# A change to a kernel

A Trainium2 kernel in raw Bass. Each change is traced through the code before it is run; then its result is given, and at the end why.

## The inputs

From the reference program:

~~~python
D_MODEL = 1024
BATCH = 1
SEQ = 1024
DEPTH = 2
DEC_BATCH = 8
DEC_SEQ = 1
PAST_LEN = 4096
PAGE_SIZE = 128
N_META = 16
N_A_LAYERS = DEPTH // 2
N_B_LAYERS = DEPTH - N_A_LAYERS
HG_HEADS = 8
HG_KDIM = 128
HG_VDIM = D_MODEL // HG_HEADS
HG_FDIM = HG_HEADS * HG_KDIM
HG_CHUNK = 64
LB_FLOOR = 1e-30
MLA_HEADS = 8
KV_LORA = 256
Q_LORA = 384
NOPE_DIM = 128
ROPE_DIM = 64
V_DIM = 128
ROPE_THETA = 10000.0
ATTN_SCALE = (NOPE_DIM + ROPE_DIM) ** -0.5
Q_BLOCK = 128
MASK_VALUE = -1e30
D_FF = 4 * D_MODEL
EPS = 1e-6
kernel_name = "yoco_hgrn2_mla_decoder_step"
~~~

The reference program's inputs, by name, type and shape:

~~~text
x_prompt: float32 [1, 1024, 1024]
x_sample: float32 [8, 1, 1024]
state_hgrn: float32 [1, 8, 8, 128, 128]
cache_ckv: float32 [320, 128, 256]
cache_krope: float32 [320, 128, 64]
page_table: int32 [8, 32]
meta_tokens: float32 [16, 1024]
norm_mix: float32 [2, 1024]
norm_mlp: float32 [2, 1024]
norm_final: float32 [1024]
hg_wq: float32 [1, 1024, 1024]
hg_wf: float32 [1, 1024, 1024]
hg_wi: float32 [1, 1024, 1024]
hg_wg: float32 [1, 1024, 1024]
hg_gnorm: float32 [1, 1024]
hg_wo: float32 [1, 1024, 1024]
hg_lower_bounds: float32 [1, 1024]
norm_kv: float32 [1024]
w_dkv: float32 [1024, 256]
kv_norm: float32 [256]
w_kr: float32 [1024, 64]
w_uk: float32 [256, 8, 128]
w_uv: float32 [256, 8, 128]
w_dq: float32 [1, 1024, 384]
q_norm: float32 [1, 384]
w_uq: float32 [1, 384, 8, 192]
w_o: float32 [1, 1024, 1024]
w_up: float32 [2, 1024, 4096]
w_down: float32 [2, 4096, 1024]
~~~

## The kernel

This version passes the check below. Parts that the changes do not touch are left out, as marked.

~~~python
from contextlib import ExitStack
import numpy as np
import concourse.bass as bass
from concourse import mybir
F32 = mybir.dt.float32
F32R = mybir.dt.float32r
I32 = mybir.dt.int32
ALU = mybir.AluOpType
ACT = mybir.ActivationFunctionType
AX = mybir.AxisListType
P = 128
D = 1024
KD = D // P
# ... lines 14 to 16 left out
NB = 3
TC = 350
T = NB * TC
NT = -(-NTOK // P)
FULL = PROMPT // P
# ... lines 22 to 25 left out
KV, QL, NOPE, ROPE = 256, 384, 128, 64
KC, KQ = KV // P, QL // P
D_FF = 4 * D
# ... lines 29 to 65 left out
    k.h_at = -(-nc.sbuf_base // 32) * 32
# ... lines 67 to 75 left out
    k.rstd = sb("rstd", [P, T])
# ... lines 77 to 101 left out
    k.sq_ready = sem("sq_ready")
    k.sq_added = sem("sq_added")
    k.root_ready = sem("root_ready")
    k.rstd_ready = sem("rstd_ready")
    k.hi_ready = sem("hi_ready")
    k.x_ready = sem("x_ready")
# ... lines 108 to 125 left out
def split_blocks(k, pool, count, widths=(WB, WB), first=0, n0=None):
    nc, n0, per = k.nc, (k.n_w if n0 is None else n0) + first, len(widths)
    assert n0 % 2 == 0 and per % 2 == 0 and count % per == 0
    with pool.Fori(0, count // per) as i:
        for j, width in enumerate(widths):
# ... lines 131 to 133 left out
            raw, high, low = (w[:, slot, 0:width] for w in (k.w_raw, k.w_hi, k.w_lo))
# ... lines 135 to 137 left out
def split_block(k, pool, n, width):
    nc, slot = k.nc, n % 2
    raw, high, low = (w[:, slot, 0:width] for w in (k.w_raw, k.w_hi, k.w_lo))
# ... lines 141 to 150 left out
def split_scaled(k, pool, n, width, gain, count):
    nc, slot = k.nc, n % 2
    raw, high, low = (w[:, slot, 0:KD * width] for w in (k.w_raw, k.w_hi, k.w_lo))
# ... lines 154 to 178 left out
def w_parts(k, slot, width, at=0, m=P):
# ... lines 180 to 229 left out
        last = k.nc.tensor.matmul(k.G[:, g % 2, c, 0:TC], k.ones[:, :], total[:, c * TC:(c + 1) * TC],
                                  start=True, stop=True)
    last.then_inc(k.g_done, 1)
def load_tokens(k):
# ... lines 234 to 236 left out
    with ExitStack() as mem:
# ... lines 238 to 241 left out
        first, last, consts, ident_in, filled = (passing_sem(k, n) for n in (
            "x_first", "x_last", "consts", "ident_in", "filled"))
        pairs = [(t, min(t + 2, FULL)) for t in range(1, FULL, 2)]
# ... lines 245 to 344 left out
    at, out = 0, {}
# ... lines 346 to 350 left out
def hgrn(k, w_out):
# ... lines 352 to 369 left out
    with ExitStack() as mem:
# ... lines 371 to 393 left out
        total, root, sq = K, Q, qf
# ... lines 395 to 397 left out
        x_hi = sb("h_x_hi", [P, KD, T], F32R)
        x_lo_at = nc.sbuf_base
        x_lo = sb("h_x_lo", [P, KD, T], F32R)
# ... lines 401 to 429 left out
        with nc.Block() as block:
# ... lines 431 to 796 left out
            def _(dve):
# ... lines 798 to 813 left out
                raw, e, share, rest, floor = (lb[:, :, j] for j in range(5))
# ... lines 815 to 845 left out
                def join_gates(m, src):
                    at, n = where[2 * m]
                    pairs = src[:, 0:2 * n].rearrange("p (n two) -> p n two", two=2)
# ... lines 849 to 874 left out
                def rec(h, slot):
                    if 1 <= slot <= len(LEVELS):
# ... lines 877 to 888 left out
                        pairs = src[:, 0:2 * n2].rearrange("p (n two) -> p n two", two=2)
# ... lines 890 to 995 left out
                def low(n):
                    head = EARLY_HEADS[n] if n < n_early else HEADS - 1
                    src = o_head[:, :] if head >= HEADS - 2 else o_back[:, head, :]
                    dve.wait_ge(k.hi_ready, x_out0 + n + 1)
                    nc.vector.tensor_tensor(x_lo[:, head, :], src, x_hi[:, head, :],
                                            ALU.subtract).then_inc(k.x_ready, 1)
# ... lines 1002 to 1026 left out
def first_product(k, pe, n, g, slot, g_slot, x, x0, nk, width, norm=None, tiles=None):
# ... lines 1028 to 1032 left out
    for i, t in enumerate(tiles):
        if norm and i == nk - 1:
            norm()
        pe.wait_ge(k.x_ready, x0 + i + 1)
        last = products(k.nc, banks(k, g_slot), w_parts(k, slot, width), x, (t,), nk, tiles[0], tiles[-1])
    last.then_inc(k.g_done, 1)
    k.w_held = True
def block_product(k, pe, n, g, slot, g_slot, x, nk, width, at=(0,), m=P, own=False):
# ... lines 1041 to 1047 left out
        last = products(k.nc, outs, w, x, range(1, nk), nk)
# ... lines 1049 to 1057 left out
PAIRS = D_FF // (2 * P)
KH = KD // 2
OP_BYTES = KH * HALF * 4
PIECE = KH * P * 4
HALF_BYTES = HALF * 4
HALF_ROOM = -(-HALF_BYTES // 32) * 32
RINGS = 4
OPERANDS = {"P1": ("A11", "B11"), "P2": ("A12", "B21"), "P3": ("S4", "B22"), "P4": ("A22", "T4"),
# ... lines 1066 to 1073 stand in the diff
    return WEIGHTS if p else ("A11", "A12", "S2", "S3", "A22", "S1", "S4")
def in_steps(early, late, middle=(), last=(), first=()):
    out = list(first)
    for i in range(2 if first else 0, PAIRS + 1):
# ... lines 1078 to 1090 left out
PRODUCT = counted(*product_order())
# ... lines 1092 to 1104 left out
EXACT_X = counted(*[(x, j) for j in range(KH) for x in ("T1", "T2")], ("T4", 0), ("T4", 1), ("T4", 2), ("T3", 0),
                  ("T4", 3), ("T3", 1), ("T3", 2), ("T3", 3))
SQUARE = counted(*[(t, c) for t in range(KD) for c in range(2)])
D_GROUPS = D_FF // (2 * KH * P)
D_UNITS = KD // 2
D_SLOTS = 12
D_LEAD = 4
D_BANKS = ("b", "a0", "a1", "c")
SIDES_OF = {"P1": (0, 0), "P2": (0, 0), "P6": (0, 1), "P3": (0, 1), "P7": (1, 1), "P5": (1, 1), "P4": (1, 0)}
# ... lines 1114 to 1123 stand in the diff
DOWN = [x for g in range(D_GROUPS) for x in down_group(g)]
DOWN_AT = {x: n for n, x in enumerate(DOWN)}
# ... lines 1126 to 1163 stand in the diff
D_LOW = {x: len(LOW_X) + n for x, n in counted(*[x[1:] for _, x in D_DVE if x[0] == "low"]).items()}
D_HIGH = {x: len(HIGH_X) + n for x, n in counted(*[x for _, x in D_ACT]).items()}
D_LOADED = [16 * sum(len(RAW_OF[down_weight(m)]) for m in range(n % D_SLOTS, n + 1, D_SLOTS)) for n in range(len(DOWN))]
# ... lines 1167 to 1187 stand in the diff
        self.up, self.down = k.dram["w_up"][layer], k.dram["w_down"][layer]
        def sem(name):
            if layer == 0:
                k.mlp_sems[name] = k.lasting_sem("f_" + name)
            return k.mlp_sems[name]
        self.up_done, self.early_out, self.taken, self.quarter, self.squared = (
            sem(n) for n in ("up_done", "early_out", "taken", "quarter", "squared"))
        self.a_stored = [sem(f"a_stored{j}") for j in range(RINGS)]
        self.raw_in = {x: sem("raw_" + x) for x in ("A11", "A12", "A21", "A22")}
        self.summed, self.w_high, self.w_ready = sem("summed"), sem("w_high"), sem("w_ready")
        self.x_exact, self.x_high, self.x_low = sem("x_exact"), sem("x_high"), sem("x_low")
# ... lines 1199 to 1201 left out
        self.piece_in = [sem(f"piece_in{j}") for j in range(D_SLOTS)]
        self.operand_in = {x: sem("operand_" + x) for x in ("B11", "B12", "B21", "B22")}
        self.added = sem("added")
        self.w0, self.g0 = k.n_w, k.n_g
        self.sq_next, self.x_next = k.n_sq, k.n_x
# ... lines 1207 to 1209 left out
    def at(self, name, value):
        return value + self.layer * TOTALS[name]
    def place(self, first_at, later_at, tail_at, ua, x_hi, x_lo, g_before):
        k, nc, layer = self.k, self.k.nc, self.layer
        self.ua, self.x_hi, self.x_lo = ua, x_hi, x_lo
# ... lines 1215 to 1217 left out
        def at(name, shape, dt, offset):
            return nc.alloc_sbuf_tensor_at(f"{name}_{layer}", shape, dt, offset=offset)
# ... lines 1220 to 1231 left out
        tail = [tail_at + 2 * HALF_BYTES + n * PIECE for n in range(4)]
        raw, hi, lo = k.w_raw_at, k.w_hi_at, k.w_lo_at
        low_at = {"A11": raw, "A12": raw + PIECE, "S3": tail[0], "A22": tail[1], "S1": tail[3], "S2": hi, "S4": lo}
        high_at = {"A11": tail[2], "A12": lo + PIECE, "S2": hi + PIECE, "S1": hi + 2 * PIECE, "S3": raw + 2 * PIECE,
                   "A22": raw + 3 * PIECE, "S4": hi + 3 * PIECE}
        assert (3 + RINGS + 1) * HALF_ROOM + 6 * OP_BYTES <= 2 * X_BYTES and PIECE <= HALF_ROOM
        self.second_lo = {x: at(f"w{x}_lo_second", [P, KH, P], F32R, e_at + (3 + RINGS - 1 + n) * HALF_ROOM)
# ... lines 1239 to 1254 stand in the diff
        self.d_lo = [at(f"d_lo{n}", [P, KH, P], F32R, pair[1]) for n, pair in enumerate(pairs)]
        self.d_raw = [at(f"d_raw{n}", [P, KH, P], F32, pair[1]) for n, pair in enumerate(pairs)]
        self.total = k.rstd[:, 0:2 * HALF].rearrange("p (c n) -> p c n", c=2)
    def both(self, slot):
# ... lines 1259 to 1264 left out
    def residual(self, t):
        return self.k.h[:, t, :]
    def side(self, t, c):
        return self.k.h[:, t, c * HALF:(c + 1) * HALF]
    def gain(self, t):
        return self.k.g_mlp[:, self.layer, t:t + 1]
    def square(self, t):
        return self.ua[:, t % 2, :]
    def low_of(self, x, p):
        return self.second_lo[x] if p == 1 and x in self.second_lo else self.w_lo[p % 2][x]
    def product_done(self, n):
# ... lines 1276 to 1281 stand in the diff
        slot = "S3" if x == "A21" else x
        row, col = int(x[2]) - 1, 2 * p + int(x[1]) - 1
        src = self.up[:, col * P:(col + 1) * P].rearrange("(j two p) n -> p two j n", two=2, p=P)[:, row, :, :]
        sp.dma_start(self.w_raw[p % 2][slot][:, :, :], src).then_inc(self.raw_in[x], 16)
# ... lines 1286 to 1292 left out
    def store(self, sp, x, p):
# ... lines 1294 to 1296 left out
        sp.dma_start(self.k.kept_a[f, :, c * HALF:(c + 1) * HALF],
                     self.ring[(n - 1) % RINGS][:, :]).then_inc(self.a_stored[(n - 1) % RINGS], 16)
    def load_h(self, sp, t):
        sp.dma_start(self.k.h[:, t, :], self.k.kept_h[t]).then_inc(self.h_back[t], 16)
    def load_piece(self, sp, n):
        _, g, u = DOWN[n]
        for x, dst in zip(RAW_OF[down_weight(n)], (self.d_raw, self.d_spare)):
            row, col = int(x[2]) - 1, 2 * u + int(x[1]) - 1
            src = self.down[g * 2 * KH * P:(g + 1) * 2 * KH * P, col * P:(col + 1) * P].rearrange(
                "(j two p) n -> p two j n", two=2, p=P)[:, row, :, :]
            sp.dma_start(dst[n % D_SLOTS][:, :, :], src).then_inc(self.piece_in[n % D_SLOTS], 16)
# ... lines 1308 to 1314 stand in the diff
            "(j two) p n -> p two j n", two=2)[:, row, :, :]
        dst = self.t1_raw if where == "hi" else self.op_raw[name]
        sp.dma_start(dst[:, :, :], src).then_inc(self.operand_in[block], 16)
    def sp(self, sp, final):
        k, w0, g0 = self.k, self.w0, self.g0
        sp.wait_ge(k.w_split, w0 - 2 + 3)
        for x in ("A11", "A21", "A22", "A12"):
            self.load_raw(sp, x, 0)
        for t in range(KD - 1):
            final(t)
# ... lines 1325 to 1334 stand in the diff
        for x in ("A21", "A11", "A12"):
            self.raw_used(sp, x, 1)
            self.load_raw(sp, x, 2)
        sp.wait_ge(self.up_done, self.at("up_done", PRODUCT["P4", 0]))
# ... lines 1339 to 1343 left out
        for i in range(2, PAIRS):
            if i + 1 < PAIRS:
                sp.wait_ge(self.up_done, self.at("up_done", PRODUCT["P7", i - 1]))
                for x in ("A11", "A21", "A12"):
                    self.raw_used(sp, x, i)
                    self.load_raw(sp, x, i + 1)
                sp.wait_ge(self.up_done, self.at("up_done", PRODUCT["P4", i - 1]))
# ... lines 1351 to 1356 stand in the diff
                self.load_operand(sp, "B21", 0)
# ... lines 1358 to 1364 stand in the diff
            self.store(sp, "C12", i - 1)
        last = PAIRS - 1
# ... lines 1367 to 1399 stand in the diff
                sp.wait_ge(self.up_done, self.product_done(n))
            if more:
                self.load_piece(sp, n + D_SLOTS)
# ... lines 1403 to 1409 stand in the diff
        k, nc = self.k, self.k.nc
        for p in range(PAIRS):
            for x in weight_order(p):
                pool.wait_ge(self.w_high, self.at("w_high", WEIGHT[x, p]))
                if p != 1 or x not in self.second_lo:
                    pool.wait_ge(self.summed, self.at("summed", SUM["S2" if x == "A11" else "S4", p]))
                nc.gpsimd.tensor_tensor(self.low_of(x, p)[:, :, :], self.w_raw[p % 2][x][:, :, :],
                                        self.w_hi[p % 2][x][:, :, :], ALU.subtract).then_inc(self.w_ready, 1)
        for n in range(len(DOWN)):
# ... lines 1419 to 1423 left out
            nc.gpsimd.tensor_tensor(self.d_lo[n % D_SLOTS][:, :, :], self.d_raw[n % D_SLOTS][:, :, :],
                                    self.d_hi[n % D_SLOTS][:, :, :], ALU.subtract).then_inc(self.w_ready, 1)
        if self.latent_next:
            pool.wait_ge(self.up_done, self.product_done(len(DOWN) - 8))
            split_scaled(k, pool, self.w0, P, k.g_kv[:, :], k.n_scaled + 1)
    def act(self, act, final):
        k, nc = self.k, self.k.nc
        copy = ACT.Copy
# ... lines 1432 to 1434 left out
        def exact(x, j, t, c):
            nc.scalar.activation(self.op_raw[x][:, j, :], self.side(t, c), copy,
                                 scale=self.gain(t)).then_inc(self.x_high, 1)
        def high(x, j):
            act.wait_ge(self.x_exact, self.at("x_exact", EXACT_X[x, j]))
            nc.scalar.activation(self.op_hi[x][:, j, :], self.op_raw[x][:, j, :], copy).then_inc(self.x_high, 1)
        def squares(t):
            for c in range(2):
                if t and t != KD - 2:
                    act.wait_ge(self.sq_summed, self.at("sq_summed", SQUARE[t - 1 - (t == KD - 1), c]))
                nc.scalar.activation(self.squares_at(t, c), self.side(t, c), ACT.Square).then_inc(self.sq_there, 1)
        def weight(x, p):
# ... lines 1447 to 1450 left out
            nc.scalar.activation(self.w_hi[p % 2][x][:, :, :], self.w_raw[p % 2][x][:, :, :],
                                 copy).then_inc(self.w_high, 1)
        def early(e, x, p):
            act.wait_ge(self.up_done, self.at("up_done", PRODUCT[x, p]))
# ... lines 1455 to 1457 left out
            nc.scalar.activation(dst, self.both(f"a{p % 2}"), copy).then_inc(self.early_out, 1)
        def square(x, p):
            n = QUARTERS[x, p]
            act.wait_ge(self.quarter, self.at("quarter", n))
            ring = self.ring[(n - 1) % RINGS][:, :]
# ... lines 1463 to 1469 stand in the diff
                                 copy).then_inc(self.x_high, 1)
        def high_piece(n):
            x, (_, g, u) = down_weight(n), DOWN[n]
            if x[0] == "A":
# ... lines 1474 to 1489 stand in the diff
            nc.scalar.activation(self.op_hi["B22"][:, j, :], self.op_raw["B22"][:, j, :],
                                 copy).then_inc(self.x_high, 1)
        def root(c):
            act.wait_ge(self.norm_done, self.at("norm_done", c + 1))
# ... lines 1494 to 1555 left out
        for i in range(2, PAIRS):
# ... lines 1557 to 1561 left out
            if i == 2:
                weight("A11", i + 1)
            if i + 1 < PAIRS:
# ... lines 1565 to 1570 stand in the diff
            square("C12", i - 1)
            early("E2", "P6", i)
            if i + 1 < PAIRS:
                for x in ("S3", "A22", "S4"):
                    weight(x, i + 1)
        last = PAIRS - 1
        for half in range(2):
            high_operand("B21", 0, half)
        for n in range(D_LEAD):
            high_piece(n)
# ... lines 1581 to 1597 stand in the diff
            a, b = OPERANDS[x]
            pe.wait_ge(self.w_ready, self.at("w_ready", WEIGHT[a, p]))
            half_product(b, {"hi": self.w_hi[p % 2][a], "lo": self.low_of(a, p)}, slot, first,
                         [LOW_X[b, j] if p == 0 else None for j in range(KH)])
        def down_product(n):
            e, g, u = DOWN[n]
            x, slot = OPERANDS[e][1], n % D_SLOTS
            pe.wait_ge(self.w_ready, self.at("w_ready", len(WEIGHT) + n + 1))
# ... lines 1606 to 1612 stand in the diff
        def half_product(b, w, slot, first, low_there):
            moving = {"hi": self.op_hi[b], "lo": self.op_lo[b]}
            for j in range(KH):
# ... lines 1616 to 1624 left out
            last.then_inc(self.up_done, 1)
# ... lines 1626 to 1666 left out
        last = PAIRS - 1
# ... lines 1668 to 1680 left out
    def low_11(self, dve, t):
        j = t // 2
        dve.wait_ge(self.x_high, self.at("x_high", HIGH_X["B11", j]))
        self.k.nc.vector.scalar_tensor_tensor(out=self.op_lo["B11"][:, j, :], in0=self.side(t, 0), scalar=self.gain(t),
                                              in1=self.op_hi["B11"][:, j, :], op0=ALU.mult,
                                              op1=ALU.subtract).then_inc(self.x_low, 1)
    def exact_t1(self, dve, t):
        j = t // 2
        dve.wait_ge(self.x_high, self.at("x_high", HIGH_X["Y1", j]))
        raw = self.op_raw["T1"][:, j, :]
        self.k.nc.vector.scalar_tensor_tensor(out=raw, in0=self.side(t, 1), scalar=self.gain(t), in1=raw, op0=ALU.mult,
                                              op1=ALU.subtract).then_inc(self.x_exact, 1)
    def exact_t2(self, dve, t, added):
        j = t // 2
        dve.wait_ge(self.k.g_free, added)
        dve.wait_ge(self.x_exact, self.at("x_exact", EXACT_X["T1", j]))
        self.k.nc.vector.scalar_tensor_tensor(out=self.op_raw["T2"][:, j, :], in0=self.side(t, 1), scalar=self.gain(t),
                                              in1=self.op_raw["T1"][:, j, :], op0=ALU.mult,
                                              op1=ALU.subtract).then_inc(self.x_exact, 1)
    def low_21(self, dve, t):
        j = t // 2
        dve.wait_ge(self.x_high, self.at("x_high", HIGH_X["B21", j]))
        self.k.nc.vector.scalar_tensor_tensor(out=self.op_lo["B21"][:, j, :], in0=self.side(t, 0), scalar=self.gain(t),
                                              in1=self.op_hi["B21"][:, j, :], op0=ALU.mult,
                                              op1=ALU.subtract).then_inc(self.x_low, 1)
# ... lines 1706 to 1743 left out
    def sum_weights(self, dve, x, p):
        raw = self.w_raw[p % 2]
# ... lines 1746 to 1756 left out
    def dve(self, dve):
# ... lines 1758 to 1766 left out
        def add_early(x, p):
            n = QUARTERS[x, p]
            if n > RINGS:
                dve.wait_ge(self.a_stored[(n - 1) % RINGS], self.at("a_stored", 16 * ((n - 1) // RINGS)))
            e, last, slot = {"C11": ("E1", "P2", "b"), "C22": ("E3", "P5", "c"), "C12": ("E2", "P3", "c")}[x]
            dve.wait_ge(self.early_out, self.at("early_out", EARLY_OUT[e, p]))
            dve.wait_ge(self.up_done, self.at("up_done", PRODUCT[last, p]))
# ... lines 1774 to 1779 left out
        def take(x, p):
            n = QUARTERS[x, p]
            if x == "C21":
                if n > RINGS:
                    dve.wait_ge(self.a_stored[(n - 1) % RINGS], self.at("a_stored", 16 * ((n - 1) // RINGS)))
                dve.wait_ge(self.up_done, self.at("up_done", PRODUCT["P4", p]))
# ... lines 1786 to 1789 left out
        def t4(j):
            dve.wait_ge(self.x_exact, self.at("x_exact", EXACT_X["T2", j]))
            nc.vector.scalar_tensor_tensor(out=self.op_raw["T4"][:, j, :], in0=self.side(2 * j + 1, 0),
                                           scalar=self.gain(2 * j + 1), in1=self.op_raw["T2"][:, j, :],
                                           op0=ALU.mult, op1=ALU.subtract).then_inc(self.x_exact, 1)
        def inverse(c):
            dve.wait_ge(self.rooted, self.at("rooted", c + 1))
            nc.vector.reciprocal(self.total[:, c, :], self.sq[:, c, :]).then_inc(self.scaled, 1)
            dve.wait_ge(self.scaled, self.at("scaled", c + 1))
        def t3(j):
            dve.wait_ge(self.x_high, self.at("x_high", HIGH_X["Y2", j]))
            nc.vector.scalar_tensor_tensor(out=self.op_raw["T3"][:, j, :], in0=self.side(2 * j, 1),
                                           scalar=self.gain(2 * j), in1=self.op_raw["B22"][:, j, :],
                                           op0=ALU.mult, op1=ALU.subtract).then_inc(self.x_exact, 1)
# ... lines 1804 to 1839 left out
        for i in range(2, PAIRS):
# ... lines 1841 to 1845 left out
                    self.sum_weights(dve, x, i + 1)
            take("C12", i - 1)
            if i + 1 < PAIRS:
# ... lines 1849 to 1860 stand in the diff
            nc.vector.tensor_tensor(self.op_lo[x][:, 2 * half:2 * half + 2, :], self.down_half(x, half),
                                    self.op_hi[x][:, 2 * half:2 * half + 2, :], ALU.subtract).then_inc(self.x_low, 1)
        def refills(n):
# ... lines 1864 to 1868 left out
        def sum_pieces(x, g, u):
            n = {e: DOWN_AT[e, g, u] for e in ("P1", "P3", "P4", "P5", "P6", "P7")}
            raw = {e: self.d_raw[n[e] % D_SLOTS][:, :, :] for e in n}
            spare = {e: self.d_spare[n[e] % D_SLOTS][:, :, :] for e in ("P3", "P5")}
            arrives = {"S1": ("P5",), "S4a": ("P3",), "S4": (), "S3": ("P1", "P7"), "S2": ("P4",)}[x]
            for e in arrives:
                dve.wait_ge(self.piece_in[n[e] % D_SLOTS], self.piece_loaded(n[e]))
# ... lines 1876 to 1883 stand in the diff
                             "S3": ("P7", raw["P7"], raw["P1"], ALU.subtract),
                             "S2": ("P6", raw["P7"], raw["P4"], ALU.add)}[x]
            nc.vector.tensor_tensor(raw[out], a, b, op).then_inc(self.summed, 1)
        def add(n):
            e, g, u = DOWN[n]
            row, c = SIDES_OF[e]
            t = 2 * u + row
            if n < D_STEPS and t < KD - 1:
                dve.wait_ge(self.h_back[t], self.at("h_back", 16))
# ... lines 1893 to 1930 stand in the diff
    keys = Keys()
    def sb(name, shape, dt=F32):
        return mem.enter_context(k.nc.sbuf_tensor(name, shape, dt))
# ... lines 1934 to 1948 left out
        last = k.nc.tensor.matmul(k.G[0:ROPE, g[1], c, 0:TC], rot, src[:, c * TC:(c + 1) * TC],
                                  start=True, stop=True)
# ... lines 1951 to 1953 left out
def latents(k, keys):
# ... lines 1955 to 1961 left out
    with ExitStack() as mem:
# ... lines 1963 to 1973 left out
        total = scratch[:, 2 * T:3 * T]
        tok = scratch[:, 0:NT * (KV + ROPE)].rearrange("p (t n) -> p t n", t=NT)
        g_c = sb("g_c", [P, KC])
        csq, csq_added, c_root, c_done, c_hi, kr_lin, roped, kr_hi, consts, tok_there = (
            passing_sem(k, "c_" + n) for n in ("sq", "added", "root", "done", "hi", "kr_lin", "roped", "kr_hi", "consts",
                                               "tok"))
        c_lin, cleared = passing_sem(k, "c_lin"), passing_sem(k, "c_cleared")
        with nc.Block() as block:
# ... lines 1982 to 2004 left out
            def _(act):
# ... lines 2006 to 2013 left out
                for t in range(KC):
                    act.wait_ge(c_lin, t + 1)
                    nc.scalar.activation(sq[:, t, :], c32[:, t, :], ACT.Square).then_inc(csq, 1)
# ... lines 2017 to 2164 left out
def prompt_attention(k, keys, scratch):
# ... lines 2166 to 2219 left out
    with ExitStack() as mem:
# ... lines 2221 to 2234 left out
        top, bottom, total, share = (sb("a_" + n, [P, 4]) for n in ("top", "bottom", "total", "share"))
# ... lines 2236 to 2262 left out
        with nc.Block() as block:
# ... lines 2264 to 2300 left out
            def _(pe):
# ... lines 2302 to 2322 left out
                def piece(x):
                    pe.wait_ge(piece_out, before_in_bank(x))
                    kind = x[0]
# ... lines 2326 to 2410 left out
            def _(act):
                act.dma_start(causal[:, :], dr["causal"]).then_inc(consts, 16)
                def high(x):
                    kind, h, c = x
# ... lines 2415 to 2494 left out
            def _(dve):
# ... lines 2496 to 2509 left out
                    nc.vector.tensor_tensor(qn[h % 2]["lo"][:, cols(c)], at, qn[h % 2]["hi"][:, cols(c)], ALU.subtract)
# ... lines 2511 to 2514 left out
                    nc.vector.tensor_tensor(kn[h % 2]["lo"][:, at], bank(x), kn[h % 2]["hi"][:, at],
                                            ALU.subtract).then_inc(piece_out, 1)
# ... lines 2517 to 2542 left out
                def split_low(h):
                    at, other = (slice(a * ROPE, (a + 1) * ROPE) for a in (h % 2, 1 - h % 2))
# ... lines 2545 to 2605 left out
EARLY = SEQ // (SPAN * P)
# ... lines 2607 to 2611 left out
HEAD_ORDER = (2, 3, 4, 5, 6, 7, 0, 1)
# ... lines 2613 to 2617 left out
def sample_attention(k, scratch):
    nc, dr = k.nc, k.dram
    every = DEC * CHUNKS
    steps = EARLY + every
    with ExitStack() as mem:
# ... lines 2623 to 2717 left out
        with nc.Block() as block:
# ... lines 2719 to 2825 left out
            def _(pe):
# ... lines 2827 to 2896 left out
                def piece(n, t, thirds):
                    first, last = t == HEAD_ORDER[0], t == HEAD_ORDER[-1]
# ... lines 2899 to 3018 left out
            def _(dve):
# ... lines 3020 to 3092 left out
                def low(x):
# ... lines 3094 to 3189 left out
def finish(k):
# ... lines 3191 to 3194 left out
    with ExitStack() as mem:
# ... lines 3196 to 3198 left out
        total, root, inverse = (sb("y_" + n, [P, NT]) for n in ("total", "root", "inverse"))
# ... lines 3200 to 3285 left out
    half = ROPE // 2
# ... lines 3287 to 3316 left out
~~~

## The check

Each version is built for the chip and then run in the instruction-level simulator with its race detector on. The run must end, and the outputs must be finite and agree with the reference within bounds. A version can fail by a data race, a semaphore race, a deadlock, NaN or inf, wrong values, a read of memory that it has not written, or a refusal by the build. The simulator fills memory that was never written with NaN and refuses most reads of bytes that still belong to an earlier tile.

## Change 1, to the kernel above

~~~diff
--- before.py
+++ after.py
@@ -1066,8 +1066,8 @@
             "P5": ("S1", "T1"), "P6": ("S2", "T2"), "P7": ("S3", "T3")}
 WEIGHTS = ("A11", "A12", "S2", "S1", "S3", "A22", "S4")
 SUMS = ("S1", "S3", "S2", "S4")
-FIRST_X, LATER_X = ("B21", "B11", "T1", "T2"), ("T3", "T4", "B22")
-LAST_WEIGHT_AT = ("A11", "A12", "S2", "S1", "S3", "A22", "S4")
+FIRST_X, LATER_X = ("B21", "T2", "B11", "T1"), ("T3", "T4", "B22")
+LAST_WEIGHT_AT = ("A11", "S3", "A12", "A22", "S2", "S4", "S1")
 def counted(*events):
     return {e: n + 1 for n, e in enumerate(events)}
 def weight_order(p):
@@ -1114,10 +1114,10 @@
 GOES_ON = {"P6": "P1", "P7": "P6", "P4": "P7", "P3": "P5"}
 RAW_OF = {"A12": ("A12",), "S1": ("A21", "A22"), "S4": ("A11", "A12"), "A11": ("A11",), "S2": (), "S3": ("A21",),
           "A22": ("A22",)}
-NORM_TILES = (0, 2, 1, 3, 4, 6, 5, 7)
+NORM_TILES = (1, 3, 0, 2, 5, 7, 4, 6)
 def down_group(g):
     out = [("P2", g, u) for u in range(D_UNITS)]
-    for products_of in (("P5", "P3"), ("P1", "P6", "P7", "P4")):
+    for products_of in (("P1", "P6", "P7", "P4"), ("P5", "P3")):
         for a in (0, 2):
             out += [(e, g, u) for e in products_of for u in (a, a + 1)]
     return out
@@ -1126,38 +1126,33 @@
 D_STEPS = len(DOWN) // D_GROUPS
 def down_weight(n):
     return OPERANDS[DOWN[n][0]][0]
+SUM_STEPS = {0: (("S3", 0), ("S3", 1)), 1: (("S2", 0),), 2: (("S2", 1),), 8: (("S3", 2), ("S3", 3)),
+             10: (("S2", 2), ("S2", 3)), **{s: tuple((x, u) for x in ("S1", "S4a", "S4")) for s, u in (
+                 (14, 0), (15, 1), (18, 2), (19, 3))}}
 def down_sums(n):
-    out = []
-    if n + D_LEAD < len(DOWN):
-        e, g, u = DOWN[n + D_LEAD]
-        out += {"P5": [(x, g, u) for x in ("S1", "S4a", "S4")], "P1": [("S3", g, u)], "P6": [("S2", g, u)]}.get(e, [])
-    return out
-def at_steps(first, steps, names):
-    return [(first + s, x) for s, x in zip(steps, names)]
-def twice(*names):
-    return [(x, half) for x in names for half in range(2)]
-def down_refills(kind):
+    return [(x, n // D_STEPS, u) for x, u in SUM_STEPS.get(n % D_STEPS, ())]
+FIRST_DVE = (("low", "B11", 0, 1), ("low", "T2", 2, 3), ("exact", "T4", 4, 5), ("low", "T3", 5, 6), ("low", "T4", 7, 8),
+             ("exact", "T1", 9, 11), ("low", "T1", 12, 13), ("low", "B22", 16, 17))
+SECOND_DVE = (("exact", "T3", -8, -7), ("exact", "T2", -6, -5), ("low", "B21", -4, -3), ("low", "B11", -2, -1),
+              ("low", "T2", 0, 1), ("exact", "T4", 2, 3), ("low", "T3", 4, 4), ("low", "T4", 5, 6), ("exact", "T1", 7, 8),
+              ("low", "T1", 9, 11), ("low", "B22", 12, 13))
+LATER_DVE = (("low", "B21", -12, -11), ("exact", "T3", -8, -7), ("exact", "T2", -6, -5), ("low", "B11", -4, -3),
+             ("low", "T2", -2, -1), ("exact", "T4", 1, 2), ("low", "T3", 3, 4), ("low", "T4", 5, 6),
+             ("exact", "T1", 7, 8), ("low", "T1", 9, 11), ("low", "B22", 12, 13))
+FIRST_ACT = (("T2", 0, 0), ("T3", 2, 3), ("T4", 5, 6), ("T1", 10, 12), ("B22", 8, 9))
+LATER_ACT = (("B21", -16, -15), ("B11", -8, -7), ("T3", -6, -5), ("T2", -4, -3), ("T4", 3, 4), ("T1", 8, 9),
+             ("B22", 10, 11))
+def at_steps(tables, first):
     out = []
     for g in range(D_GROUPS):
-        at = g * D_STEPS
-        if kind == "dve":
-            steps = (6, 6, 7, 7, 8, 9, 9, 10, 10, 11, 12, 12, 13, 14) if g == 0 else range(14)
-            names = [("exact", *x) for x in twice("T3", "T2")] + [("low", *x) for x in twice("B11")]
-            names += [("exact", *x) for x in twice("T4")] + [("low", *x) for x in twice("T2", "T3", "T4")]
-            out += [(s, (what, x, g, half)) for s, (what, x, half) in at_steps(at, steps, names)]
-            steps = (-1, -1, -1, -1, 0, 1, 2, 3) if g == 0 else (-7, -6, -12, -11, -9, -8, -5, -4)
-            names = [("low", *x) for x in twice("B21")] + [("exact", *x) for x in twice("T1")]
-            names += [("low", *x) for x in twice("T1", "B22")]
-            out += [(max(at + s, -1), (what, x, g, half)) for s, (what, x, half) in zip(steps, names)]
-        else:
-            steps = (6, 7, 7, 8, 8, 9, 10, 11) if g == 0 else (2, 3, 4, 5, 6, 7, 9, 10)
-            out += [(s, (x, g, half)) for s, (x, half) in at_steps(at, steps, twice("B11", "T3", "T2", "T4"))]
-            steps = (-1, -1, -1, -1, 1, 2) if g == 0 else (-14, -13, -11, -10, -8, -7)
-            out += [(max(at + s, -1), (x, g, half)) for s, (x, half) in zip(steps, twice("B21", "T1", "B22"))]
-    return sorted(out, key=lambda x: x[0])
+        for *what, a, b in tables[min(g, len(tables) - 1)]:
+            out += [(g * D_STEPS + s, (*what, g, half)) for half, s in enumerate((a, b))]
+    return [(-1, x) for x in first] + sorted(out, key=lambda x: x[0])
 def of_step(table, n):
     return [x for at, x in table if at == n]
-D_DVE, D_ACT = down_refills("dve"), down_refills("act")
+BEFORE_DVE = [(what, x, 0, half) for what, x in (("low", "B21"), ("exact", "T3"), ("exact", "T2")) for half in range(2)]
+BEFORE_ACT = [(x, 0, half) for x in ("B11", "B21") for half in range(2)]
+D_DVE, D_ACT = at_steps((FIRST_DVE, SECOND_DVE, LATER_DVE), BEFORE_DVE), at_steps((FIRST_ACT, LATER_ACT), BEFORE_ACT)
 D_PRODUCT = {x: len(PRODUCT) + n + 1 for n, x in enumerate(DOWN)}
 D_SUM = {x: len(SUM) + n for x, n in counted(*[x for n in range(len(DOWN)) for x in down_sums(n)]).items()}
 D_EXACT = {x: len(EXACT_X) + n for x, n in counted(*[x[1:] for _, x in D_DVE if x[0] == "exact"]).items()}
@@ -1167,21 +1162,22 @@
 D_SLOT_LOADS = [16 * sum(len(RAW_OF[down_weight(m)]) for m in range(j, len(DOWN), D_SLOTS)) for j in range(D_SLOTS)]
 OPERAND_LOADS = {"B21": ("B21", "lo", "B21"), "T1": ("B12", "lo", "T1"), "T1b": ("B11", "hi", "T1"), "B22": ("B22", "lo", "B22"),
                  "B11": ("B11", "lo", "B11"), "T2": ("B22", "lo", "T2"), "T3": ("B12", "lo", "T3"), "T4": ("B21", "lo", "T4")}
-FIRST_LOADS = [(x, 0) for x in ("B21", "T1", "T1b", "B22", "B11", "T2", "T3", "T4")]
-LATER_LOADS = [((g - 1) * D_STEPS + s, (x, g)) for g in range(1, D_GROUPS) for s, x in (
-    (12, "B21"), (13, "T1"), (14, "T1b"), (18, "B22"), (21, "B11"), (23, "T2"), (25, "T3"), (27, "T4"))]
-OPERAND_IN = {}
-for name, group_of in FIRST_LOADS + [x for _, x in LATER_LOADS]:
-    half_of = OPERAND_LOADS[name][0]
-    OPERAND_IN[name, group_of] = 16 * (1 + sum(OPERAND_LOADS[x][0] == half_of for x, _ in OPERAND_IN))
-TILE_ADDED = {2 * u + m: DOWN_AT[e, D_GROUPS - 1, u] + 1 for u in range(D_UNITS) for m, e in ((0, "P6"), (1, "P4"))}
+FIRST_LOADS = [(x, 0) for x in ("B11", "B21", "T2", "T1", "T4", "T1b", "B22")]
+LATER_LOADS = sorted([(s, (x, 0)) for s, x in ((1, "T1b"), (3, "B22"))] + [
+    ((g - 1) * D_STEPS + s, (x, g)) for g in range(1, D_GROUPS) for s, x in (
+        (6, "B21"), (14, "B11"), (16, "T2"), (17, "T3"), (19, "T4"), (25, "T1"), (26, "T1b"), (30, "B22"))])
+OPERAND_IN, BLOCK_LOADS = {}, {x: 0 for x in ("B11", "B12", "B21", "B22")}
+for name, group_of in FIRST_LOADS + [x for _, x in LATER_LOADS if x[1]]:
+    BLOCK_LOADS[OPERAND_LOADS[name][0]] += 16
+    OPERAND_IN[name, group_of] = BLOCK_LOADS[OPERAND_LOADS[name][0]]
+TILE_ADDED = {2 * u + m: DOWN_AT[e, D_GROUPS - 1, u] + 1 for u in range(D_UNITS) for m, e in ((0, "P3"), (1, "P5"))}
 TOTALS = {"up_done": len(PRODUCT) + len(DOWN), "early_out": len(EARLY_OUT), "taken": len(TAKEN),
           "quarter": len(QUARTERS), "squared": len(QUARTERS), "a_stored": 16 * len(QUARTERS) // RINGS,
           "raw_in": 16 * PAIRS, "summed": len(SUM) + len(D_SUM), "w_high": len(WEIGHT) + len(DOWN),
           "w_ready": len(WEIGHT) + len(DOWN), "x_exact": len(EXACT_X) + len(D_EXACT),
           "x_high": len(HIGH_X) + len(D_HIGH), "x_low": len(LOW_X) + len(D_LOW), "sq_there": len(SQUARE),
           "sq_summed": len(SQUARE), "norm_done": 2, "rooted": 2, "scaled": 2, "h_kept": 16 * (KD - 1), "h_back": 16,
-          "added": len(DOWN), "operand_in": 16 * 2 * D_GROUPS}
+          "added": len(DOWN)}
 class Mlp:
     def __init__(self, k, layer, latent_next=False):
         self.k, self.layer, self.latent_next = k, layer, latent_next
@@ -1239,16 +1235,16 @@
                           for n, x in enumerate(("A11", "A12"))}
         self.w_raw, self.w_hi, self.w_lo = ({}, {}), ({}, {}), ({}, {})
         for x in WEIGHTS:
-            other = k.h_at + 2 * PIECE * LAST_WEIGHT_AT.index(x)
+            other = k.h_at + -(-LAST_WEIGHT_AT.index(x) * T * 4 // 32) * 32
             for j, (high, low) in enumerate(((high_at[x], low_at[x]), (other, other + PIECE))):
                 self.w_hi[j][x] = at(f"w{x}_hi{j}", [P, KH, P], F32R, high)
                 self.w_lo[j][x] = at(f"w{x}_lo{j}", [P, KH, P], F32R, low)
                 self.w_raw[j][x] = at(f"w{x}_raw{j}", [P, KH, P], F32, low)
         self.t1_raw = at("T1_second", [P, KH, HALF], F32, first_at + FIRST_X.index("T1") * (X_BYTES // 2))
         e = [e_at + n * HALF_ROOM for n in range(3 + RINGS + 1)]
-        pairs = [(raw + 2 * PIECE, raw + 3 * PIECE), (hi + 2 * PIECE, hi + 3 * PIECE), (lo + 2 * PIECE, lo + 3 * PIECE),
-                 (e[0], e[7]), tail[0:2], tail[2:4], (raw, raw + PIECE), (hi, hi + PIECE), (lo, lo + PIECE),
-                 (e[1], e[2]), (e[3], e[4]), (e[5], e[6])]
+        pairs = [(lo + 2 * PIECE, lo + 3 * PIECE), tail[0:2], tail[2:4], (e[0], e[7]), (raw, raw + PIECE),
+                 (hi, hi + PIECE), (e[1], e[4]), (e[6], e[5]), (lo, lo + PIECE), (raw + 2 * PIECE, raw + 3 * PIECE),
+                 (hi + 2 * PIECE, hi + 3 * PIECE), (e[2], e[3])]
         assert len(pairs) == D_SLOTS
         self.d_hi = [at(f"d_hi{n}", [P, KH, P], F32R, pair[0]) for n, pair in enumerate(pairs)]
         self.d_spare = [at(f"d_spare{n}", [P, KH, P], F32, pair[0]) for n, pair in enumerate(pairs)]
@@ -1276,6 +1272,10 @@
         return self.at("up_done", len(PRODUCT) + n + 1)
     def piece_loaded(self, n):
         return self.layer * D_SLOT_LOADS[n % D_SLOTS] + D_LOADED[n]
+    def operand_there(self, x, g):
+        return self.layer * BLOCK_LOADS[OPERAND_LOADS[x][0]] + OPERAND_IN[x, g]
+    def ring_stored(self, j):
+        return self.at("a_stored", 16 * (4 * PAIRS // RINGS))
     def down_half(self, x, half):
         return self.op_raw[x][:, 2 * half:2 * half + 2, :]
     def load_raw(self, sp, x, p):
@@ -1308,7 +1308,7 @@
     def load_operand(self, sp, x, g):
         block, where, name = OPERAND_LOADS[x]
         row, c = int(block[1]) - 1, int(block[2]) - 1
-        there = self.at("operand_in", OPERAND_IN[x, g])
+        there = self.operand_there(x, g)
         if there > 16:
             sp.wait_ge(self.operand_in[block], there - 16)
         src = self.k.kept_a[g * 2 * KH:(g + 1) * 2 * KH, :, c * HALF:(c + 1) * HALF].rearrange(
@@ -1325,10 +1325,10 @@
             sp.dma_start(k.kept_h[t], k.h[:, t, :]).then_inc(self.h_kept, 16)
         sp.wait_ge(self.h_kept, self.at("h_kept", 16 * (KD - 1)))
         sp.wait_ge(self.x_high, self.at("x_high", HIGH_X["Y2", KH - 1]))
-        for j, names in ((0, ("A11", "A12")), (2, ("A21", "A22"))):
+        sp.wait_ge(self.x_exact, self.at("x_exact", EXACT_X["T3", 1]))
+        for names in (("A11", "A12"), ("A21", "A22")):
             for x in names:
                 self.raw_used(sp, x, 0)
-            sp.wait_ge(self.x_exact, self.at("x_exact", EXACT_X["T3", j]))
             for x in names:
                 self.load_raw(sp, x, 1)
         sp.wait_ge(self.up_done, self.at("up_done", PRODUCT["P7", 0]))
@@ -1351,6 +1351,10 @@
                 self.raw_used(sp, "A22", i)
                 self.load_raw(sp, "A22", i + 1)
             self.store(sp, "C22", i - 1)
+            if i == PAIRS - 1:
+                sp.wait_ge(self.up_done, self.at("up_done", PRODUCT["P1", i]))
+                self.load_operand(sp, "B11", 0)
+                self.load_piece(sp, 0)
             self.store(sp, "C21", i - 1)
             if i == PAIRS - 1:
                 sp.wait_ge(self.up_done, self.at("up_done", PRODUCT["P2", i]))
@@ -1358,7 +1362,7 @@
             self.store(sp, "C11", i)
             if i == PAIRS - 1:
                 sp.wait_ge(self.up_done, self.at("up_done", PRODUCT["P3", i - 1]))
-                for n in range(3):
+                for n in (1, 2):
                     self.load_piece(sp, n)
                 sp.wait_ge(self.taken, self.at("taken", TAKEN["C11", i]))
                 self.load_piece(sp, 3)
@@ -1367,33 +1371,27 @@
         self.load_h(sp, 0)
         for n in (4, 5):
             self.load_piece(sp, n)
+        self.load_h(sp, 2)
+        self.load_piece(sp, 8)
         sp.wait_ge(self.up_done, self.at("up_done", PRODUCT["P6", last]))
-        self.load_h(sp, 1)
-        self.load_piece(sp, 6)
+        self.load_operand(sp, "T2", 0)
         sp.wait_ge(self.up_done, self.at("up_done", PRODUCT["P5", last]))
-        for x in ("T1", "T1b"):
-            self.load_operand(sp, x, 0)
-        self.load_h(sp, 2)
-        self.load_piece(sp, 7)
-        sp.wait_ge(self.up_done, self.at("up_done", PRODUCT["P7", last]))
-        self.load_h(sp, 3)
+        self.load_operand(sp, "T1", 0)
+        for n in (9, 10):
+            self.load_piece(sp, n)
+        self.load_h(sp, 4)
+        self.load_h(sp, 6)
+        sp.wait_ge(self.a_stored[0], self.ring_stored(0))
+        self.load_piece(sp, 11)
         self.store(sp, "C22", last)
-        self.load_piece(sp, 8)
         sp.wait_ge(self.up_done, self.at("up_done", PRODUCT["P4", last]))
-        self.load_h(sp, 4)
+        self.load_operand(sp, "T4", 0)
         self.store(sp, "C21", last)
+        for t in (1, 3):
+            self.load_h(sp, t)
         sp.wait_ge(self.up_done, self.at("up_done", PRODUCT["P3", last]))
-        self.load_h(sp, 6)
-        self.load_operand(sp, "B22", 0)
+        self.load_h(sp, 5)
         self.store(sp, "C12", last)
-        self.load_piece(sp, 9)
-        self.load_h(sp, 5)
-        for j in range(RINGS):
-            sp.wait_ge(self.a_stored[j], self.at("a_stored", 16 * (4 * PAIRS // RINGS)))
-        for n in (10, 11):
-            self.load_piece(sp, n)
-        for x in ("B11", "T2", "T3", "T4"):
-            self.load_operand(sp, x, 0)
         for n in range(len(DOWN)):
             more = n + D_SLOTS < len(DOWN) and RAW_OF[down_weight(n + D_SLOTS)]
             if more or of_step(LATER_LOADS, n):
@@ -1403,7 +1401,7 @@
             for x, g in of_step(LATER_LOADS, n):
                 self.load_operand(sp, x, g)
         if self.latent_next:
-            for j, n in ((0, len(DOWN) - 10), (1, len(DOWN) - 4)):
+            for j, n in ((0, len(DOWN) - 12), (1, len(DOWN) - 7)):
                 sp.wait_ge(self.up_done, self.product_done(n))
                 load_block(k, sp, w0 + j, j, KD, P, rows_of(k.dram["w_dkv"], KD, j * P, P))
     def pool(self, pool):
@@ -1463,7 +1461,7 @@
             nc.scalar.activation(ring, ring, ACT.Square).then_inc(self.squared, 1)
         def high_operand(x, g, half):
             if x[0] == "B":
-                act.wait_ge(self.operand_in[x], self.at("operand_in", OPERAND_IN[x, g]))
+                act.wait_ge(self.operand_in[x], self.operand_there(x, g))
             else:
                 act.wait_ge(self.x_exact, self.at("x_exact", D_EXACT[x, g, half]))
             nc.scalar.activation(self.op_hi[x][:, 2 * half:2 * half + 2, :], self.down_half(x, half),
@@ -1474,16 +1472,18 @@
                 act.wait_ge(self.piece_in[n % D_SLOTS], self.piece_loaded(n))
             else:
                 act.wait_ge(self.summed, self.at("summed", D_SUM[x, g, u]))
+            if n == 7:
+                act.wait_ge(self.a_stored[3], self.ring_stored(3))
             nc.scalar.activation(self.d_hi[n % D_SLOTS][:, :, :], self.d_raw[n % D_SLOTS][:, :, :],
                                  copy).then_inc(self.w_high, 1)
-        def norm_tile(i):
-            t, tile_t = NORM_TILES[i], k.h[:, NORM_TILES[i], :]
+        def norm_high(i):
+            t = NORM_TILES[i]
+            act.wait_ge(self.added, self.at("added", TILE_ADDED[t]))
+            nc.scalar.activation(self.x_hi[:, t, :], k.h[:, t, :], copy).then_inc(k.hi_ready, 1)
+        def norm_square(i):
             if i >= 2:
                 act.wait_ge(k.sq_added, self.sq_next + i - 1)
-            act.wait_ge(self.added, self.at("added", TILE_ADDED[t]))
-            act.wait_ge(self.up_done, self.product_done(len(DOWN) - 10 if t < KH else DOWN_AT["P6", D_GROUPS - 1, 3]))
-            nc.scalar.activation(self.square(i), tile_t, ACT.Square).then_inc(k.sq_ready, 1)
-            nc.scalar.activation(self.x_hi[:, t, :], tile_t, copy).then_inc(k.hi_ready, 1)
+            nc.scalar.activation(self.square(i), k.h[:, NORM_TILES[i], :], ACT.Square).then_inc(k.sq_ready, 1)
         def exact_22(j):
             exact("B22", j, 2 * j + 1, 1)
         def high_22(j):
@@ -1565,6 +1565,9 @@
                 weight("A12", i + 1)
             square("C21", i - 1)
             square("C11", i)
+            if i == PAIRS - 1:
+                for half in range(2):
+                    high_operand("B11", 0, half)
             if i + 1 < PAIRS:
                 weight("S2", i + 1)
                 weight("S1", i + 1)
@@ -1581,17 +1584,21 @@
         early("E3", "P7", last)
         square("C22", last)
         square("C21", last)
-        for half in range(2):
-            high_operand("T1", 0, half)
         square("C12", last)
         for n in range(len(DOWN)):
             for x, g, half in of_step(D_ACT, n):
                 high_operand(x, g, half)
             if n + D_LEAD < len(DOWN):
                 high_piece(n + D_LEAD)
+            if self.latent_next and n in (len(DOWN) - 6, len(DOWN) - 5):
+                norm_high(n - len(DOWN) + 6)
         if self.latent_next:
-            for i in range(KD):
-                norm_tile(i)
+            for i in range(2):
+                norm_square(i)
+            for i in range(2, KD):
+                norm_high(i)
+            for i in range(2, KD):
+                norm_square(i)
     def pe(self, pe):
         k, nc, g0 = self.k, self.k.nc, self.g0
         def product(x, p, slot, first=False):
@@ -1606,7 +1613,7 @@
             if e in GOES_ON:
                 pe.wait_ge(self.added, self.at("added", DOWN_AT[GOES_ON[e], g, u] + 1))
             elif n >= D_UNITS:
-                before = {"P2": ("P4", g - 1, u), "P5": ("P2", g, u), "P1": ("P3", g, u)}[e]
+                before = {"P2": ("P3", g - 1, u), "P1": ("P2", g, u), "P5": ("P4", g, u)}[e]
                 pe.wait_ge(self.added, self.at("added", DOWN_AT[before] + 1))
             half_product(x, {"hi": self.d_hi[slot], "lo": self.d_lo[slot]}, D_BANKS[u], e not in GOES_ON,
                          [D_LOW[x, g, j // 2] if u in (0, 2) and j % 2 == 0 else None for j in range(KH)])
@@ -1849,12 +1856,13 @@
                 self.sum_weights(dve, "S4", i + 1)
         def exact_operand(x, g, half):
             at = {y: self.down_half(y, half) for y in ("B11", "T1", "T2", "T3", "T4")}
-            for y in {"T1": ("T1", "T1b"), "T2": ("B11",), "T3": ("T2", "T3"), "T4": ("T4",)}[x]:
-                dve.wait_ge(self.operand_in[OPERAND_LOADS[y][0]], self.at("operand_in", OPERAND_IN[y, g]))
+            needs = {"T1": ("T1", "T1b"), "T2": ("B11",), "T3": ("T2", "T3" if g else "T1"), "T4": ("T4",)}[x]
+            for y in needs:
+                dve.wait_ge(self.operand_in[OPERAND_LOADS[y][0]], self.operand_there(y, g))
             if x in ("T2", "T4"):
                 dve.wait_ge(self.x_exact, self.at("x_exact", D_EXACT["T3" if x == "T2" else "T2", g, half]))
             a, b = {"T1": (at["T1"], self.t1_raw[:, 2 * half:2 * half + 2, :]), "T2": (at["B11"], at["T3"]),
-                    "T3": (at["T3"], at["T2"]), "T4": (at["T4"], at["T2"])}[x]
+                    "T3": (at["T3" if g else "T1"], at["T2"]), "T4": (at["T4"], at["T2"])}[x]
             nc.vector.tensor_tensor(at[x], a, b, ALU.subtract).then_inc(self.x_exact, 1)
         def low_operand(x, g, half):
             dve.wait_ge(self.x_high, self.at("x_high", D_HIGH[x, g, half]))
@@ -1876,8 +1884,10 @@
             after = {"S4a": "S1", "S4": "S4a", "S2": "S3"}.get(x)
             if after:
                 dve.wait_ge(self.summed, self.at("summed", D_SUM[after, g, u]))
-            if x == "S2":
+            if x == "S2" and n["P6"] >= D_SLOTS:
                 dve.wait_ge(self.up_done, self.product_done(n["P6"] - D_SLOTS))
+            elif x == "S2" and u < 2:
+                dve.wait_ge(self.a_stored[1 + u], self.ring_stored(1 + u))
             out, a, b, op = {"S1": ("P5", raw["P5"], spare["P5"], ALU.add),
                              "S4a": ("P3", raw["P3"], raw["P5"], ALU.subtract),
                              "S4": ("P3", raw["P3"], spare["P3"], ALU.add),
@@ -1893,38 +1903,41 @@
             dve.wait_ge(self.up_done, self.product_done(n))
             side = halves(self.side(t, c))
             nc.vector.tensor_tensor(side, side, self.both(D_BANKS[u]), ALU.add).then_inc(self.added, 1)
-        def norm_tile(i):
-            t, total = NORM_TILES[i], k.rstd[:, :]
+        def norm_low(i):
+            t = NORM_TILES[i]
+            dve.wait_ge(k.hi_ready, self.x_next + i + 1)
+            nc.vector.tensor_tensor(self.x_lo[:, t, :], k.h[:, t, :], self.x_hi[:, t, :],
+                                    ALU.subtract).then_inc(k.x_ready, 1)
+        def norm_add(i):
+            total = k.rstd[:, :]
             dve.wait_ge(k.sq_ready, self.sq_next + i + 1)
             if i == 0:
                 nc.vector.tensor_copy(total, self.square(i)).then_inc(k.sq_added, 1)
             else:
                 dve.wait_ge(k.sq_added, self.sq_next + i)
                 nc.vector.tensor_tensor(total, total, self.square(i), ALU.add).then_inc(k.sq_added, 1)
-            dve.wait_ge(k.hi_ready, self.x_next + i + 1)
-            nc.vector.tensor_tensor(self.x_lo[:, t, :], k.h[:, t, :], self.x_hi[:, t, :],
-                                    ALU.subtract).then_inc(k.x_ready, 1)
         last = PAIRS - 1
-        refills_before = [x for x in of_step(D_DVE, -1) if x[1] == "B21"]
-        for _, x, g, half in refills_before:
+        for _, x, g, half in BEFORE_DVE[:2]:
             low_operand(x, g, half)
         take("C22", last)
         take("C21", last)
-        for half in range(2):
-            exact_operand("T1", 0, half)
+        for _, x, g, half in BEFORE_DVE[2:4]:
+            exact_operand(x, g, half)
         take("C12", last)
-        normed = 0
+        for _, x, g, half in BEFORE_DVE[4:]:
+            exact_operand(x, g, half)
         for n in range(len(DOWN)):
             add(n)
             for x, g, u in down_sums(n):
                 sum_pieces(x, g, u)
             refills(n)
-            if self.latent_next and n in (103, 104, 105, 107):
-                norm_tile(normed)
-                normed += 1
+            if self.latent_next and n >= len(DOWN) - 6:
+                norm_low(n - len(DOWN) + 6)
         if self.latent_next:
-            for i in range(normed, KD):
-                norm_tile(i)
+            for i in range(6, KD):
+                norm_low(i)
+            for i in range(KD):
+                norm_add(i)
 class Keys:
     pass
 def alloc_keys(k, mem):
~~~

### Trace

1. The hunks in order.
   - `FIRST_X`, `LAST_WEIGHT_AT`: operand and odd-pair weight placement in SBUF.
   - `NORM_TILES`, `down_group`: order of the norm's tiles and of the 28 products per group.
   - `SUM_STEPS` replaces the old body of `down_sums`, and the DVE/ACT tables replace `down_refills`. They order `op_raw`, `op_hi`, `op_lo` and the counts of `x_exact`, `x_high`, `x_low`, `summed`.
   - Load tables, `BLOCK_LOADS`, `TILE_ADDED`, `TOTALS`: operand loads; T3 of group 0 is no longer loaded.
   - `other`, `pairs`: addresses of odd weights and the 12 piece slots.
   - `operand_there`, `ring_stored`: wait values.
   - `sp`: order of loads around the last up pair.
   - `act`: early B11, norm split in two, wait on `a_stored[3]`.
   - `pe`: `before` map.
   - `dve`: `exact_operand`, S2 waits, norm split, refills before the loop.

2. Product order. Constants: `PAIRS`=16, `KH`=4, `D_GROUPS`=4, `D_STEPS`=28, `len(DOWN)`=112. Group 0: P2 at 0-3; P1 4,5; P6 6,7; P7 8,9; P4 10,11; P1 12,13; P6 14,15; P7 16,17; P4 18,19; P5 20,21; P3 22,23; P5 24,25; P3 26,27. `before` gives P1 after P2, P5 after P4, P2 after P3 of g-1, which is this order. `TILE_ADDED` uses P3 for row 0 and P5 for row 1. `SIDES_OF` puts P3 at (0,1) and P5 at (1,1), each the last product touching its row.

3. Do the weight sums meet their pieces? S3 u=0 at step 0 needs pieces 4 and 8, both loaded before the loop. S2 u=0 at step 1 writes slot 6; `high_piece(6)` runs at act step 2. S2 u=2 at step 10 writes piece 14 in slot 2 after `product_done(2)`. P5 u=3 is piece 25, loaded after product 13 and summed at 19. Group 1: S3 at step 28 needs piece 37, loaded after product 25. The forward counts fit. The pool's in-place waits are on left-out lines.

4. Are the odd weights safe in the h tiles? The stride is 4200 bytes rounded up to 32, so at most 24 bytes slip, and a pair takes 4096. Each lies inside its tile. Tiles 0 and 2 hold A11 and A12; 4 and 6 hold S2 and S1, reloaded after P5; 1 and 3 hold S3 and A22, reloaded after P4; 5 holds S4, reloaded after P3. Seven `load_h` calls remain. This closes.

5. Operand semaphores. In group 0, B11 counts B11=16 then T1b=32; B21 counts B21=16, T4=32; B22 counts T2=16, B22=32; B12 counts T1=16. The issue order agrees, with T1b at step 1 and B22 at step 3. Over four groups B12 gets 7 loads, 112, the layer stride that `BLOCK_LOADS` gives. `load_operand` waits `there - 16`, so no two loads of one block are in flight together. Closed.

6. Does group 0's T3 write a busy buffer? `exact_operand("T3")` now runs after `take("C21", last)`, which waits for P4 of the last pair. The SP sequence places P7 before P4 in the old waits, so the last reader of T3 appears finished. Its inputs are `at["T1"]` and `at["T2"]`, covered by `("T2", "T3" if g else "T1")`. T1 raw is first overwritten by exact T1, at steps 9 and 11.

7. Which bytes do the low parts overwrite? `low_operand` writes `self.op_lo[x]` from `down_half(x)`, which is `op_raw[x]`. `t1_raw` sits at `first_at + index * (X_BYTES // 2)` and is the "hi" destination. A slot of X_BYTES//2 is 8·1050·4/2 = 16800 bytes; `OP_BYTES` is 4·524·4 = 8384. One operand therefore has room for two buffers. `OPERAND_LOADS` calls the `op_raw` destination "lo", and exact T1 subtracts `t1_raw` from `op_raw["T1"]`, so raw is not the hi buffer. Raw and lo are one buffer, as `w_raw`/`w_lo` and `d_raw`/`d_lo` are explicitly. The defining lines 1220-1231 are left out; the sizes printed leave this reading.

8. Does every exact read precede the low write of its source? T2 reads B11 and T3. Group 0: exact T2 is before the loop, low B11 at 0,1, low T3 at 5,6. Group 1: exact T2 at -6,-5, low B11 at -2,-1. Group 2: -6,-5 against -4,-3. These close.

9. T4 reads `at["T2"]`: `"T4": (at["T4"], at["T2"])`. Removed code listed exact T4 ahead of low T2. `FIRST_DVE` has `("low", "T2", 2, 3)` and then `("exact", "T4", 4, 5)`. `SECOND_DVE` has low T2 at 0,1 and exact T4 at 2,3. `LATER_DVE` has -2,-1 and 1,2. In every group T4 now reads bytes that low T2 has rewritten, so B21 minus the residue of T2 is formed.

10. Is that read ordered after the write? `exact_operand` waits `operand_in` and `x_exact` for exact T2, which is met earlier. Nothing in it waits `x_low`. Trace group 0, half 0: `x_low` beyond the up phase counts B21 1,2, B11 3,4, T2 5,6. Low T2 half 0 issues at step 2. Before T4 half 0, DVE passes `add(3)` and `add(4)`, waiting for products 3 and 4. Product 4 (P1, B11) needs count 4 at most; product 3 uses B21. Neither needs count 5, and product 6 is the first to need T2. So no wait chain covers low T2 before T4 reads it.

11. Could DVE queue order close it? The Trainium skill's VectorE page says that the pipeline drain does not make a same-engine read-after-write safe, though one intervening DVE op removed the measured staleness. The kernel puts explicit waits on its own DVE results (`scaled` in `inverse`, `sq_added` in `norm_add`, `summed` through `after`). The read is thus an unwaited dependence, and even if served in order its values are wrong.

12. Remaining places. Norm: `norm_square(i)` waits `sq_added` before reusing `square(i)`, and `norm_low` waits `hi_ready`. Act's early `norm_high` for tiles 1 and 3 waits `added`. Piece 7's high write waits ring 3, while S2 for u=0,1 waits rings 1 and 2. No nearer fault appears.

13. Weighing: the low T2 / exact T4 inversion occurs in all four groups. Its unwaited read should be met by the race detector in group 0, before outputs are compared; wrong values would follow if same-queue order were accepted. A data race is forecast, with wrong values second.

Verdict before the run: it fails with a data race (chance of passing: 9 in 100).

### Result

The version read memory that it had not written, or went out of bounds.

~~~text
RuntimeError: Attempt to read data for sbuf tensor T2_raw_0_245 (id: 61) accessed memory that's potentially conflicting with
  - T2_lo_0_244 (line 1215, 
~~~

## Trying a fix

Step 9 found it: `T2_raw_0_245` is the view that exact T4 reads, and `T2_lo_0_244` the view that low T2 has written over it; the message is cut after line 1215. A wait cannot restore those bytes, so exact T4 must precede low T2 in all three tables.

~~~diff
--- before.py
+++ after.py
@@ -1132,11 +1132,11 @@
 def down_sums(n):
     return [(x, n // D_STEPS, u) for x, u in SUM_STEPS.get(n % D_STEPS, ())]
-FIRST_DVE = (("low", "B11", 0, 1), ("low", "T2", 2, 3), ("exact", "T4", 4, 5), ("low", "T3", 5, 6), ("low", "T4", 7, 8),
+FIRST_DVE = (("low", "B11", 0, 1), ("exact", "T4", 2, 3), ("low", "T2", 4, 5), ("low", "T3", 5, 6), ("low", "T4", 7, 8),
              ("exact", "T1", 9, 11), ("low", "T1", 12, 13), ("low", "B22", 16, 17))
 SECOND_DVE = (("exact", "T3", -8, -7), ("exact", "T2", -6, -5), ("low", "B21", -4, -3), ("low", "B11", -2, -1),
-              ("low", "T2", 0, 1), ("exact", "T4", 2, 3), ("low", "T3", 4, 4), ("low", "T4", 5, 6), ("exact", "T1", 7, 8),
+              ("exact", "T4", 0, 1), ("low", "T2", 2, 3), ("low", "T3", 4, 4), ("low", "T4", 5, 6), ("exact", "T1", 7, 8),
               ("low", "T1", 9, 11), ("low", "B22", 12, 13))
 LATER_DVE = (("low", "B21", -12, -11), ("exact", "T3", -8, -7), ("exact", "T2", -6, -5), ("low", "B11", -4, -3),
-             ("low", "T2", -2, -1), ("exact", "T4", 1, 2), ("low", "T3", 3, 4), ("low", "T4", 5, 6),
+             ("exact", "T4", -2, -1), ("low", "T2", 1, 2), ("low", "T3", 3, 4), ("low", "T4", 5, 6),
              ("exact", "T1", 7, 8), ("low", "T1", 9, 11), ("low", "B22", 12, 13))
 FIRST_ACT = (("T2", 0, 0), ("T3", 2, 3), ("T4", 5, 6), ("T1", 10, 12), ("B22", 8, 9))
~~~

Each half of T2 is now read by exact T4 before low T2 replaces it. Low T2 ends at step 5, 3 or 2, ahead of product 6, so no cycle arises there. The order within the exact and within the low operations is unchanged, so `D_EXACT` and `D_LOW` keep their values. T4's load precedes its new place in every group. The remaining risk is a fault hidden in the pool's left-out waits; a pass is likely. Chance of passing: 88 in 100.

The patched version failed with a data race.

~~~text
RaceCondition: Single-core race (core 0)
WRITE(ua_0_238) without proper synchronization with prior op READ(d_hi1_0_315) which is Pool instruction #287, but this WRITE is only synchronized with Pool instructions through #283.
Prior Instruction I-1855 :  PL TensorTensor wait:S[f_summed]>=143 out=[dt.float32r@d_lo1_0_339_set:[[512, 128], [1, 512]]] in=[dt.float32@d_raw1_0_351_set:[[512, 128], [1, 512]], dt.float32r@d_hi1_0_315_set:[[512, 128], [1, 512]]] op=AluOpType.subtract  update:S[f_w_ready]++1
Current Instruction I-11071 : ACT Activation out=[dt.float32@ua_0_238_set:[[3150, 128], [1, 1050]]] in=[dt.float32@h_set+1050:[[8400, 128], [1, 1050]], 0, 1, 0] func=ActivationFunctionType.Square  update:S[sq_ready]++1
~~~

### A second try, on top of the first

The first fault is gone; one that it hid now shows. The prior op is Pool's low part of piece 109: its `f_summed` wait, 143, is 64 up sums plus 79, S4a of the last group's u=3, and 109 % `D_SLOTS` is slot 1. The current op is `norm_square(0)`: it reads h tile 1 and writes `ua` over `d_hi1`. Change 1 moved both tail pairs from slots 4 and 5 to 1 and 2, so their last products go from 100 and 101 to 109 and 110, and dropped the `product_done` wait of `norm_tile`. ACT's latest wait before the square, tile 3's `added`, reaches only product 105. A repair must wait for product 110 before the first square; that covers both slots, and the loads need no new placement.

~~~diff
--- before.py
+++ after.py
@@ -1482,4 +1482,6 @@
             nc.scalar.activation(self.x_hi[:, t, :], k.h[:, t, :], copy).then_inc(k.hi_ready, 1)
         def norm_square(i):
+            if i == 0:
+                act.wait_ge(self.up_done, self.product_done(len(DOWN) - 2))
             if i >= 2:
                 act.wait_ge(k.sq_added, self.sq_next + i - 1)
~~~

Product 110 follows Pool's low parts of pieces 109 and 110 and every product that reads slots 1 and 2, so the squares come after those uses. It needs `add(108)`, which precedes `norm_low(2)`; the two earlier `norm_low` calls need only the `norm_high` calls made inside ACT's loop. No cycle follows. The address of `ua` stands on a left-out line, and a further overlap there, or another hidden fault, remains the risk. Chance of passing: 80 in 100.

The patched version passed the check.

The pass confirms both cures: exact T4 now reads T2 before its low part replaces it, and the squares wait for product 110. The patched version was not run on a chip. The "64 up sums" rest on a left-out definition. The second try's "must wait for product 110" is stricter than what is shown: the message names only slot 1, whose last product is 109, and the address of `ua` is left out, so whether the first square also touches slot 2 is not shown. The high parts queued behind it wait too. Placing the squares after all high parts would also order them, through tile 6's `added`; that was not run.

## Why change 1 failed

The deciding rule is in the check: most reads of bytes that still belong to an earlier tile are refused. The removed tables protected the operand: exact T4 ran at steps 9 and 10 of group 0 and low T2 at 10 and 11, and a stable sort kept T4 first at step 10.

The runs showed a second fault. A write needs a chain of waits back to the last read of its bytes on another engine. Formerly the wait for product 102 gave that chain.

A chip would be harmed by the first fault (not run). Between the write and the read DVE also issues `add(3)`, low T2 half 1 and `add(4)`; the Trainium skill's VectorE page measured that one intervening op ends stale reads. T4 would therefore subtract T2's residue: wrong values.

The trace in hindsight. The first fault was found in steps 7 and 9. Step 13 ranked its symptom wrongly: "its unwaited read should be met by the race detector in group 0". Step 7 had concluded that raw and lo share one buffer, and the check refuses most reads of bytes that belong to another tile, whatever the order on the queue.

Step 11 quotes the skill's remark on an intervening op but does not apply it. Step 7's byte sizes use values of `X_BYTES` and `HALF` that are not printed.

Step 12 missed the second fault: "No nearer fault appears". It checked the reuse of `square(i)` among the squares, but not the piece slots that share its bytes. The moved `pairs` and the removed `product_done` wait were both in the diff. The patched version restores such a wait.

To carry over. When a schedule table is reordered and tensors share bytes under two names, check for each later read under the old name that no write under the other name comes between it and the last write of those bytes under the old name. A read that comes after such a write can be an ownership failure first, even on one engine's queue. When slots change places, recount the last user of each and check every later write over its bytes against that count.
